# A change to a kernel

A Trainium2 kernel in raw Bass. Each change is traced through the code before it is run; then its result is given, and at the end why.

## The inputs

From the reference program:

~~~python
D_MODEL = 1024
BATCH = 1
SEQ = 256
DEPTH = 1
HEAD_DIM = 64
D_MIX = D_MODEL
N_HEADS_A = (D_MIX // 2) // HEAD_DIM
N_KV_A = 2
N_HEADS_B = (D_MIX // 2) // HEAD_DIM
DILATED_CONFIGS = ((128, 1), (512, 4), (2048, 16))
Q_BLOCK = 128
GRID_W = 64
ROPE_THETA = 10000.0
D_FF = 2816
EPS = 1e-6
NEG_INF = -1e30
A_Q = N_HEADS_A * HEAD_DIM
A_KV = N_KV_A * HEAD_DIM
B_QKV = N_HEADS_B * HEAD_DIM
QKV_COLS = A_Q + 2 * A_KV + 3 * B_QKV
QKV_SPLITS = (A_Q, A_Q + A_KV, A_Q + 2 * A_KV, A_Q + 2 * A_KV + B_QKV, A_Q + 2 * A_KV + 2 * B_QKV)
DEPTH_2 = 2
RG_WIDTH = 512
RG_HEADS = 8
RG_HEAD_DIM = RG_WIDTH // RG_HEADS
RG_CONV = 4
RG_C = 8.0
SB_HEADS = 8
SB_HEAD_DIM = 64
SB_WIDTH = SB_HEADS * SB_HEAD_DIM
SB_QBLOCK = 128
AB_IN = 2 * RG_WIDTH + 3 * SB_WIDTH
AB_MIX = RG_WIDTH + SB_WIDTH
S5_WIDTH = 512
S5_GROUP = 16
S5_GROUPS = S5_WIDTH // S5_GROUP
S5_STATE = 64
MOBA_HEADS = 4
MOBA_HEAD_DIM = 128
MOBA_WIDTH = MOBA_HEADS * MOBA_HEAD_DIM
MOBA_BLOCK = 256
MOBA_TOPK = 3
def setup_inputs(seed=0):
    out = dict(first_inputs(seed))
    for name, value in second_inputs(seed + 1).items():
        if name != "x":
            out[name + "_2"] = value
    return out
def setup_inputs(seed=0):
    import zlib
    import numpy as np
    out = dict(_drawn_inputs(seed))
    spreads = {}
    factors = {'ffn1_post_g': 3.761,
     'mix_post_g': 3.157,
     'q_norm_g': 5.809,
     'k_norm_g': 5.641,
     'ffn2_pre_g': 5.547,
     'ffn2_post_g': 7.597,
     'ab_norm_2': 8.0,
     'ab_conv_b_2': 4.82,
     'ab_gate_a_b_2': 29.134,
     'ab_gate_x_b_2': 24.065,
     'cd_norm_2': 124.736,
     'cd_lam_re_2': 64.0,
     'cd_lam_im_2': 37.76,
     'cd_log_dt_2': 45.064,
     'cd_b_re_2': 53.344,
     'cd_b_im_2': 51.032,
     'cd_c_re_2': 54.144,
     'cd_c_im_2': 52.552,
     'cd_glu_b_2': 200.0,
     'ffn_norm_2': 21.382,
     'final_norm_2': 192.588}
    for name, (base, spread) in spreads.items():
        noise = np.random.default_rng([zlib.crc32(name.encode()), seed]).standard_normal(out[name].shape)
        drawn = base * np.exp(spread * noise) if base else spread * noise
        out[name] = __import__('jax').numpy.asarray(drawn.astype(out[name].dtype))
    for name, factor in factors.items():
        out[name] = (out[name] * factor).astype(out[name].dtype)
    return out
~~~

## The kernel

This version passes the check below. Parts that the changes do not touch are left out, as marked.

~~~python
from contextlib import ExitStack
import math
import numpy as np
import concourse.bass as bass
from concourse import mybir
F32 = mybir.dt.float32
F32R = mybir.dt.float32r
ACT = mybir.ActivationFunctionType
ALU = mybir.AluOpType
AX = mybir.AxisListType
P = 128
SEQ = 256
TT = SEQ // P
D = 1024
KC = D // P
FF = 2816
FCH = FF // P
# ... lines 18 to 20 left out
GU = 2 * KC * P
N_NORM = 7
# ... lines 23 to 43 left out
COL_EPS = COL_HALFPI + 1
N_COLS = COL_EPS + 2
MIX_IN = (9, 10, 8)
MIX_OUT = 4
# ... lines 48 to 57 left out
FFN_ITEM = [part_base("ffn", n) for n in range(4)]
MIX_ITEM = [part_base("mix", n) for n in range(3)]
N_ITEMS = FFN_ITEM[3] + FCH
UNITS = [sum(MIX_IN[:m]) + MIX_OUT * m for m in range(4)]
# ... lines 62 to 64 left out
    def mark(self, instruction):
        self.count += 1
        instruction.then_inc(self.sem, 1)
    def done(self, engine):
        engine.wait_ge(self.sem, self.count)
def build(nc, a):
    with ExitStack() as ctx:
# ... lines 72 to 76 left out
        hT = [sb("hT_" + part, [P, KC, SEQ], F32R) for part in ("high", "low")]
        gu_raw = sb("gu_raw", [P, 2, GU])
        dn_raw = sb("dn_raw", [P, 2, D])
        gu = [sb("gu_" + part, [P, 2, GU], F32R) for part in ("high", "low")]
# ... lines 81 to 83 left out
        sil_s, prod_s = ffn_s[:, 0:2, :], ffn_s[:, 2:4, :]
        gpost = sb("gpost", [P, 2, D])
        ident = sb("ident", [P, P])
# ... lines 87 to 94 left out
        TABLES = 11008
        chw = sb("chw", [P, 8, SEQ])[:, :, :]
        scratch = sb("scratch", [P, TABLES + 2 * S5_TILES * SEQ])
        ps = ctx.enter_context(nc.psum_tensor("ps", [P, 8 * 512], F32))
        def bank(i, n=1):
            return ps[:, i * 512:(i + n) * 512]
        at, limit = [0], [TABLES + 2 * S5_TILES * SEQ]
        def take(n):
            at[0] += n
            assert at[0] <= limit[0], at[0]
            return scratch[:, at[0] - n:at[0]]
# ... lines 106 to 112 stand in the diff
        qkg = take(4 * HD).rearrange("p (k d) -> p k d", k=4)
# ... lines 114 to 119 left out
        vA = take(TT * P).rearrange("p (t n) -> p t n", t=TT)
        vB = take(TT * 512).rearrange("p (t n) -> p t n", t=TT)
        raw = take(2 * 512).rearrange("p (r n) -> p r n", r=2)
# ... lines 123 to 135 left out
        qS = take(4 * SEQ).rearrange("p (c s) -> p c s", c=4)
        kS = take(4 * SEQ).rearrange("p (c s) -> p c s", c=4)
        vS = take(TT * 512).rearrange("p (t n) -> p t n", t=TT)
        xc = take(4 * SEQ).rearrange("p (c s) -> p c s", c=4)
        after = at[0]
        xr = take(4 * (SEQ + 3)).rearrange("p (c s) -> p c s", c=4)
        gg = ffn_s
# ... lines 143 to 153 left out
        uT = take(4 * SEQ).rearrange("p (c s) -> p c s", c=4)
        qM = take(4 * SEQ).rearrange("p (c s) -> p c s", c=4)
        kM = take(4 * SEQ).rearrange("p (c s) -> p c s", c=4)
        vM = take(TT * 512).rearrange("p (t n) -> p t n", t=TT)
        yT = take(4 * SEQ).rearrange("p (c s) -> p c s", c=4)
        after = at[0]
# ... lines 160 to 165 left out
        st = {n: small[:, 160 + 2 * k:162 + 2 * k + 2 * (n in ("ss", "pss"))] for k, n in
# ... lines 167 to 173 left out
            return cols[:, k:k + n]
# ... lines 175 to 181 stand in the diff
            "psq_done", "pstd_ready", "gained", "x_ready", "final_ready",
            "proj_done", "proj_free", "raw_ready", "qkvar_ready", "qkstd_ready", "xn_ready", "t2_ready",
# ... lines 184 to 192 left out
        gu_loaded = [s["gu_loaded0"], s["gu_loaded1"]]
        dn_loaded = [s["dn_loaded0"], s["dn_loaded1"]]
        def loaded(item):
            return 16 * (item // 2 + 1)
# ... lines 197 to 201 left out
        def wait_used(engine, g):
            for f in range(4):
                if FFN_ITEM[f] <= g < FFN_ITEM[f] + FCH:
                    engine.wait_ge(s["up_ready"], FCH * f + g - FFN_ITEM[f] + 1)
            for m in range(3):
                if MIX_ITEM[m] <= g < MIX_ITEM[m] + MIX_IN[m] + MIX_OUT:
                    engine.wait_ge(s["proj_done"], UNITS[m] + g - MIX_ITEM[m] + 1)
        def wait_out(engine, p, t):
            if t == 0:
                engine.wait_ge(s["mix_tt0" if p % 2 else "ffn_tt0"], p // 2 + 1)
            elif p % 2 == 0:
                engine.wait_ge(s["down_done"], FCH * (p // 2 + 1))
            else:
                engine.wait_ge(s["proj_done"], UNITS[p // 2 + 1])
# ... lines 216 to 223 stand in the diff
            if r == 2:
                return kTA.unsqueeze(1)
            dst, u = {0: (qT[0], 0), 1: (qT[0], 1), 3: (qT[1], 0), 4: (qT[1], 1), 5: (kTB, 0),
# ... lines 227 to 236 left out
        for pair in range(8):
            for e in range(2):
                half = slice(64 * e, 64 * e + 64)
# ... lines 240 to 256 left out
        @block.sync
# ... lines 258 to 263 stand in the diff
                sp_.dma_start(gu_raw[:, slot, :], a["wgu"][g]).then_inc(gu_loaded[slot], 16)
            def load_dn(d, slot, guard=True):
# ... lines 266 to 272 stand in the diff
                load_gu(g, g % 2, guard=g >= 2)
# ... lines 274 to 290 left out
            for q in range(2 * TT):
                t, hs = q // 2, slice(q % 2 * 512, q % 2 * 512 + 512)
                sp_.wait_ge(s["final_ready"], q + 1)
                sp_.dma_start(a["out"][:, t, hs], postw[:, t, hs]).then_inc(s["out_stored"], 16)
            sp_.wait_ge(s["out_stored"], 16 * 2 * TT)
        @block.tensor
# ... lines 297 to 316 stand in the diff
                            if k == 0:
# ... lines 318 to 324 left out
                    i.then_inc(s["gate_ready" if w == 0 else "up_ready"], 1)
# ... lines 326 to 337 left out
                i.then_inc(s["down_done"], 1)
# ... lines 339 to 344 stand in the diff
                    for h in range(2):
                        gate_up(h, (base + h) % 2, r * 2 + (base + h), r * 2 + (G0 + h))
                        down(1 - h, r * 2 + (G0 + h - 1))
                down(1, G0 + FCH - 1, stop=True)
            def project(m, v, n, feature):
                item = MIX_ITEM[m] + v
                sl = item % 2
                pe.wait_ge(s["gu_split"], item + 1)
# ... lines 353 to 368 left out
            def project_out(m, ready):
                for u in range(MIX_OUT):
                    item = MIX_ITEM[m] + MIX_IN[m] + u
# ... lines 372 to 386 left out
            def attention(heads):
                first, last = heads[0]["a"], heads[-1]["a"]
                for step in range(first, last + 4):
# ... lines 390 to 412 left out
                    if first <= e <= last:
# ... lines 414 to 417 left out
                        for kt in range(TT):
                            i = nc.tensor.matmul(h["o"], h["v"][:, kt, :],
# ... lines 420 to 425 stand in the diff
            for v in range(9):
# ... lines 427 to 444 left out
            ffn(1, 2)
# ... lines 446 to 451 stand in the diff
                for c in range(4):
                    i = nc.tensor.matmul(bank(4 + 2 * w, 2)[:, c * SEQ:(c + 1) * SEQ], gbd[:, w, c, :],
# ... lines 454 to 497 left out
            transposes(4)
# ... lines 499 to 504 stand in the diff
            def s5_in(j):
# ... lines 506 to 547 left out
        def _(act):
            step = Step(s["act_step"])
            for name, dst in (("ident", ident[:, :]), ("cols", cols[:, :])):
                act.dma_start(dst, a[name]).then_inc(s["early_loaded"], 16)
            def first_constants():
# ... lines 553 to 556 left out
                for name, dst in (("biasB", biasB[:, :, :]), ("axial", axial[:, :, :, :]),
                                  ("qkg", qkg[:, :, :]), ("rope_b", rope_b[:, :, :, :, :])):
                    act.dma_start(dst, a[name]).then_inc(s["late_loaded"], 16)
            def first_exps():
                act.wait_ge(s["s5c_loaded"], 16)
                step.mark(nc.scalar.activation(lam["e"], col(COL_LAM, 4), ACT.Abs))
                nc.scalar.activation(s5s["dt"], col(COL_LDT, S5_TILES), ACT.Exp).then_inc(s["exp_dt"], 1)
                nc.scalar.activation(s5c[:, 2, :], s5c[:, 2, :], ACT.Exp).then_inc(s["exp_dt"], 1)
# ... lines 565 to 570 stand in the diff
                nc.scalar.activation(gu[0][:, g % 2, :], gu_raw[:, g % 2, :], ACT.Copy) \
                  .then_inc(s["gu_high"], 1)
            def dn_high_first(f):
                act.wait_ge(dn_loaded[0], loaded(FCH * f))
                nc.scalar.activation(dn[0][:, 0, :], dn_raw[:, 0, :], ACT.Copy).then_inc(s["dn_high"], 1)
# ... lines 576 to 583 stand in the diff
                        elif half == 0:
                            act.wait_ge(s["x_loaded%d" % t], 16)
                        hs = slice(half * 512, (half + 1) * 512)
                        k = 2 * t + half
                        nc.scalar.activation(postw[:, t, hs], x[:, t, hs], ACT.Square,
                                             accum_out=st["ss"][:, k:k + 1]).then_inc(s["sq_done"], 1)
                        act.wait_ge(s["sq_done"], 4 * n + k + 1)
                        if half == 0:
                            step.mark(nc.scalar.activation(st["mean0"][:, t:t + 1], st["ss"][:, k:k + 1],
                                                           ACT.Identity, scale=1.0 / D, bias=col(COL_EPS)))
                    step.done(act)
                    nc.scalar.activation(st["std"][:, t:t + 1], st["ss"][:, k:k + 1], ACT.Sqrt,
                                         scale=1.0 / D, bias=st["mean0"][:, t:t + 1]) \
                      .then_inc(s["std_ready"], 1)
            def norm_out(n):
                for c in range(KC):
                    act.wait_ge(s["hT_psum"], 4 * n + c // 2 + 1)
                    nc.scalar.activation(hT[0][:, c, :], bank(4 + c // 2)[:, c % 2 * SEQ:(c % 2 + 1) * SEQ],
                                         ACT.Copy, scale=col(COL_GAIN + n * KC + c)) \
                      .then_inc(s["hT_high"], 1)
            def ffn(f, side={}):
                base, G0 = FFN_ITEM[f], FCH * f
# ... lines 606 to 615 stand in the diff
                        if not static or G0 + i > 0:
                            act.wait_ge(s["down_done"], plain(G0))
                        nc.scalar.activation(dn[0][:, 1 - h, :], dn_raw[:, 1 - h, :], ACT.Copy) \
                          .then_inc(s["dn_high"], 1)
                    sl = (base + i) % 2
                    if not static or base + i + 2 < N_ITEMS:
                        act.wait_ge(gu_loaded[sl], arrived(base + 2))
                        act.wait_ge(s["up_ready"], plain(G0 + 1))
                        nc.scalar.activation(gu[0][:, sl, :], gu_raw[:, sl, :], ACT.Copy) \
                          .then_inc(s["gu_high"], 1)
# ... lines 626 to 628 left out
                for i in range(2, FCH, 2):
# ... lines 630 to 635 left out
                    for k in (i, i + 1):
                        step_of(k)
# ... lines 638 to 648 stand in the diff
            def next_splits(f):
# ... lines 650 to 652 left out
            def post(p):
                c = 1.0 if p % 2 else 4.0
                warm_sqrt()
                for t in range(TT):
                    wait_out(act, p, t)
                    for half in range(2):
# ... lines 659 to 665 stand in the diff
                            step.mark(nc.scalar.activation(
                                st["pmean0"][:, t:t + 1], st["pss"][:, k:k + 1], ACT.Identity,
                                scale=c / D, bias=col(COL_EPS + (p % 2 == 0))))
                    step.done(act)
                    nc.scalar.activation(st["pstd"][:, t:t + 1], st["pss"][:, k:k + 1], ACT.Sqrt,
                                         scale=c / D, bias=st["pmean0"][:, t:t + 1]) \
                      .then_inc(s["pstd_ready"], 1)
            def attention(heads):
                first, last = heads[0]["a"], heads[-1]["a"]
                for e in range(first, last + 4):
# ... lines 676 to 687 left out
                    if first <= g <= last:
# ... lines 689 to 692 left out
                        nc.scalar.activation(h["pT"], bank(3 + g % 2), ACT.Copy).then_inc(s["pt_ready"], 1)
                    g = e - 3
                    if first <= g <= last and heads[g - first]["heads_out"] is not None:
                        act.wait_ge(s["v_done"], g + 1)
# ... lines 697 to 713 stand in the diff
                nc.scalar.activation(rope_dst(r), bank(4 + r % 2)[:, 0:n * SEQ]
                                     .rearrange("p (c q) -> p c q", q=SEQ), ACT.Copy) \
                  .then_inc(s["ropT_evac"], 1)
            for v in range(9):
                if v < 7:
                    gu_high(MIX_ITEM[0] + v + 2)
                    if v >= 2:
                        act.wait_ge(s["rop_ready"], v - 1)
# ... lines 722 to 731 stand in the diff
                        nc.scalar.activation(qk["std"][:, 0:nh], qk["var"][:, 0:nh], ACT.Sqrt) \
# ... lines 733 to 736 left out
                    rope_in_out(v - 1)
# ... lines 738 to 747 stand in the diff
                if half == 0:
# ... lines 749 to 755 left out
            def s5_coefficients():
# ... lines 757 to 762 left out
                nc.scalar.activation(chw[:, 3, :], chw[:, 3, :], ACT.Sin, bias=col(COL_HALFPI), scale=-1.0) \
                  .then_inc(s["s5_trig"], 1)
# ... lines 765 to 782 stand in the diff
                step.mark(nc.scalar.activation(rga[:, c, :], rgate[:, c, :], ACT.Exp,
                                               scale=lam["neg8"][:, c:c + 1]))
            step.done(act)
# ... lines 786 to 796 stand in the diff
                act.wait_ge(s["rg_y"], c + 1)
                nc.scalar.activation(hT[0][:, c, :], xc[:, c, :], ACT.Copy).then_inc(s["rg_high"], 1)
# ... lines 799 to 813 left out
            for b in range(4):
                act.wait_ge(s["t_ready"], b + 1)
                nc.scalar.activation(zs[:, b, :, :], zs[:, b, :, :], ACT.Exp).then_inc(s["w_ready"], 1)
                if b:
# ... lines 818 to 838 stand in the diff
                act.wait_ge(s["y_sum"], c + 1)
                nc.scalar.activation(yT[:, c, :], yT[:, c, :], ACT.Gelu_apprx_tanh).then_inc(s["y_gelu"], 1)
# ... lines 841 to 844 left out
            for c in range(4):
                act.wait_ge(s["s5_y"], c + 1)
# ... lines 847 to 855 stand in the diff
            norm(7)
        @block.vector
# ... lines 858 to 863 stand in the diff
            def out_splits(m):
# ... lines 865 to 872 left out
            def low_of(c, src, name, value, done):
# ... lines 874 to 886 stand in the diff
                    nc.vector.scalar_tensor_tensor(
                        hT[1][:, c, :], bank(4 + c // 2)[:, c % 2 * SEQ:(c % 2 + 1) * SEQ],
                        col(COL_GAIN + n * KC + c), hT[0][:, c, :], ALU.mult, ALU.subtract) \
                      .then_inc(s["hT_low"], 1)
            def norm_final():
                dve.wait_ge(s["gpost_final"], 16)
                for t in range(TT):
                    dve.wait_ge(s["std_ready"], TT * N_NORM + t + 1)
                    rinv = st["rinv"][:, t:t + 1]
# ... lines 896 to 902 left out
            def ffn(f, side={}):
                base, G0 = FFN_ITEM[f], FCH * f
# ... lines 905 to 915 stand in the diff
                        dve.wait_ge(s["down_done"], plain(G0 - 1))
                    nc.vector.tensor_copy(act_s[0][:, h, :], prod_s[:, h, :]).then_inc(s["act_high"], 1)
                    dve.wait_ge(s["act_high"], plain(G0 + 1))
                    nc.vector.tensor_tensor(act_s[1][:, h, :], prod_s[:, h, :], act_s[0][:, h, :],
                                            ALU.subtract).then_inc(s["act_ready"], 1)
                    if not static or i < FCH - 1:
                        dve.wait_ge(s["dn_high"], plain(G0 + 2))
# ... lines 923 to 926 left out
                    if not static or base + i + 2 < N_ITEMS:
                        dve.wait_ge(s["gu_high"], plain(base + 3))
# ... lines 929 to 945 left out
            def post_normed(p):
# ... lines 947 to 956 left out
                for t in range(TT):
                    dve.wait_ge(s["pstd_ready"], TT * p + t + 1)
                    rinv = st["prinv"][:, t:t + 1]
                    step.mark(nc.vector.reciprocal(rinv, st["pstd"][:, t:t + 1]))
                    dve.wait_ge(s["gained"], 4 * p + 2 * t + 2)
                    step.done(dve)
                    for half in range(2):
# ... lines 964 to 972 stand in the diff
                    for half in range(2):
# ... lines 974 to 983 stand in the diff
                    if e == first and heads[0]["bias"] is not None:
                        dve.wait_ge(s["biasM_loaded"], 16)
                    if e <= last:
# ... lines 987 to 994 left out
                            nc.vector.tensor_scalar(stat[:, n_, 0:2], stat[:, n_, 0:2], -h["scale"], None,
                                                    ALU.mult).then_inc(s["max_ready"], 1)
                        else:
                            if e >= first + 2 and heads[e - first - 2]["bias"] is not None:
                                dve.wait_ge(s["p_ready"], e - 1)
                            for t in range(TT):
                                step.mark(nc.vector.tensor_tensor_reduce(
                                    out=h["exp_in"][:, t * SEQ:(t + 1) * SEQ],
                                    in0=scores[:, t * SEQ:(t + 1) * SEQ], in1=h["bias"][:, t, :],
                                    scale=h["scale"], scalar=-3e38, op0=ALU.add, op1=ALU.max,
# ... lines 1005 to 1019 left out
                    if first <= g <= last and heads[g - first]["heads_out"] is not None:
                        src, c = heads[g - first]["heads_out"]
# ... lines 1022 to 1036 stand in the diff
                    nh = tab.shape[3]
                    for t in range(TT):
# ... lines 1039 to 1045 left out
            nc.vector.reciprocal(lam["den"], lam["den"]).then_inc(s["lam_rden"], 1)
            dve.wait_ge(s["s5_arg"], 1)
            nc.vector.reciprocal(s5c[:, 2, :], chw[:, 4, :]).then_inc(s["s5_rden"], 1)
            def flat(tab):
                return tab.rearrange("p t h d -> p (t h d)")
            for r in range(7):
# ... lines 1052 to 1054 left out
                src = raw[:, r % 2, 0:w]
# ... lines 1056 to 1058 left out
                if r < 3:
# ... lines 1060 to 1075 left out
                    src = xn1[:, 0:w]
# ... lines 1077 to 1084 left out
            for v in (7, 8):
                gu_low(MIX_ITEM[0] + v + 2)
            attention(heads1)
# ... lines 1088 to 1099 stand in the diff
                step.mark(nc.vector.tensor_scalar(xc[:, c, :], xr[:, c, 0:SEQ], col(COL_CONV + c),
                                                  col(COL_CONVB + c), ALU.mult, ALU.add))
            for tap in range(1, 4):
                step.done(dve)
                for c in range(4):
                    i = nc.vector.scalar_tensor_tensor(xc[:, c, :], xr[:, c, tap:tap + SEQ],
                                                       col(COL_CONV + 4 * tap + c), xc[:, c, :],
                                                       ALU.mult, ALU.add)
                    if tap < 3:
# ... lines 1109 to 1116 stand in the diff
            step.done(dve)
            step.mark(nc.vector.scalar_tensor_tensor(rgate[:, :, :], asq, 1.0, rgate[:, :, :],
                                                     ALU.add, ALU.mult))
# ... lines 1120 to 1126 stand in the diff
            step.done(dve)
# ... lines 1128 to 1140 stand in the diff
                return bank(STICK_BANK[b], 2).rearrange("p (e q) -> p e q", e=2)[:, :, 0:384]
# ... lines 1142 to 1163 left out
            for b in range(2, 4):
                low_of(4 + b, bank(STICK_OUT[b])[:, 0:SEQ], "sbo_high", b + 1, "sbo_done")
# ... lines 1166 to 1175 stand in the diff
            def s5_modulate(j):
# ... lines 1177 to 1179 left out
                bu = bank(4 + j % 2).rearrange("p (h s) -> p h s", h=2)
                nc.vector.tensor_tensor(pc[:, j % 2, :, :], bu, both(tabC, j), ALU.mult) \
# ... lines 1182 to 1189 stand in the diff
                    s5_modulate(j + 1)
# ... lines 1191 to 1193 left out
                for h in range(2):
                    nc.vector.tensor_tensor_scan(zz[:, j % 2, h, :],
# ... lines 1196 to 1203 stand in the diff
                                               bank(6, 2)[:, c * SEQ:(c + 1) * SEQ], ALU.mult, ALU.add) \
# ... lines 1205 to 1212 left out
            attention(heads2)
# ... lines 1214 to 1219 stand in the diff
            norm_final()
# ... lines 1221 to 1372 left out
    wgu = np.concatenate([
        ffn_gu(w["ffn1_w_gate"][0], w["ffn1_w_up"][0]),
        mix_gu([qa, qkv[:, 512:], wo]),
        ffn_gu(w["ffn2_w_gate"][0], w["ffn2_w_up"][0]),
        mix_gu([ab, w["ab_w_out_2"][0]]),
        ffn_gu(w["ffn_w_gate_2"][0], w["ffn_w_up_2"][0]),
# ... lines 1379 to 1463 left out
~~~

## The check

Each version is built for the chip and then run in the instruction-level simulator with its race detector on. The run must end, and the outputs must be finite and agree with the reference within bounds. A version can fail by a data race, a semaphore race, a deadlock, NaN or inf, wrong values, a read of memory that it has not written, or a refusal by the build. The simulator fills memory that was never written with NaN and refuses most reads of bytes that still belong to an earlier tile.

## Change 1, to the kernel above

~~~diff
--- before.py
+++ after.py
@@ -106,7 +106,7 @@
         postw = scratch[:, 0:2 * D].rearrange("p (t n) -> p t n", t=TT)
         tabS = scratch[:, TABLES:TABLES + S5_TILES * SEQ].rearrange("p (j t) -> p j t", t=SEQ)
         tabC = scratch[:, TABLES + S5_TILES * SEQ:].rearrange("p (j t) -> p j t", t=SEQ)
-        diag = prod_s[:, 0, :].rearrange("p (t m) -> p t m", t=TT)
+        rB = scratch[:, TABLES - 2304:TABLES - 2048]
         at[0] = 2 * D
         biasB = take(TT * SEQ).rearrange("p (t k) -> p t k", t=TT)
         axial = take(2 * TT * HD).rearrange("p (k t d) -> p k t d", k=2, t=TT)
@@ -175,7 +175,9 @@
         s = {n: sem(n) for n in [
             "x_loaded0", "x_loaded1", "early_loaded", "s5c_loaded", "late_loaded", "ab_loaded", "cd_loaded",
             "biasM_loaded", "gu_loaded0", "gu_loaded1", "dn_loaded0", "dn_loaded1", "gpost_loaded", "gpost_ffn2", "gpost_final", "out_stored",
-            "sq_done", "std_ready", "diag_ready", "hT_psum", "hT_high", "hT_low",
+            "first_loaded", "first_high", "first_low",
+            "sq_done", "std_ready", "rinv_ready", "rB_psum", "rB_ready", "hT_psum", "hT_high", "hT_low",
+            "gate_scaled", "up_scaled", "gelu_done", "vfree",
             "gu_high", "gu_split", "dn_high", "dn_split",
             "gate_ready", "up_ready", "silu_ready", "prod_done", "act_high", "act_ready", "down_done",
             "ffn_tt0", "mix_tt0",
@@ -216,8 +218,17 @@
         def wait_unit(engine, m, j):
             if m == 0 and j < 7:
                 engine.wait_ge(s["raw_ready"], j + 1)
+            elif m == 0:
+                engine.wait_ge(s["proj_free"], j - 6)
+            elif m == 1:
+                if j < 8:
+                    engine.wait_ge(s["vfree"], j + 1)
+                else:
+                    engine.wait_ge(s["proj_free"], j - 5)
+            elif j < 6:
+                engine.wait_ge(s["vfree"], j + 9)
             else:
-                engine.wait_ge(s["proj_free"], (j - 6, j + 3, j + 13)[m])
+                engine.wait_ge(s["proj_free"], j - 1)
         def rope_heads(r):
             return 2 if r == 2 else 4
         def rope_dst(r):
@@ -258,6 +269,8 @@
         def _(sp_):
             for t in range(TT):
                 sp_.dma_start(x[:, t, :], a["x"][:, t, :]).then_inc(s["x_loaded%d" % t], 16)
+            sp_.dma_start(gu_raw[:, 0, 0:GU // 2], a["wgu"][0, :, 0:GU // 2]).then_inc(s["first_loaded"], 16)
+            sp_.dma_start(gu_raw[:, 0, GU // 2:], a["wgu"][0, :, GU // 2:]).then_inc(s["gu_loaded0"], 16)
             def load_gu(g, slot, guard=True):
                 if guard:
                     sp_.wait_ge(s["gu_split"], g - 1)
@@ -266,7 +279,7 @@
                 if guard:
                     sp_.wait_ge(s["dn_split"], d - 1)
                 sp_.dma_start(dn_raw[:, slot, :], a["wdn"][d]).then_inc(dn_loaded[slot], 16)
-            for g in range(4):
+            for g in range(1, 4):
                 if g == 2:
                     for d in range(2):
                         load_dn(d, d, guard=False)
@@ -297,20 +310,35 @@
         def _(pe):
             def transposes(n):
                 for t in range(TT):
-                    pe.wait_ge(s["diag_ready"], TT * n + t + 1)
                     for c in range(KC):
+                        if n == 0 and c == 0:
+                            pe.wait_ge(s["x_loaded%d" % t], 16)
+                        elif n > 0 and c % 4 == 0:
+                            pe.wait_ge(s["x_ready"], 4 * (n - 1) + 2 * t + c // 4 + 1)
                         at_ = (c % 2) * SEQ + t * P
-                        i = nc.tensor.matmul(bank(4 + c // 2)[:, at_:at_ + P], x[:, t, c * P:(c + 1) * P],
-                                             diag[:, t, :], start=True, stop=True)
+                        i = nc.tensor.transpose(bank(4 + c // 2)[:, at_:at_ + P], x[:, t, c * P:(c + 1) * P],
+                                                ident[:, :])
                         if t == 1 and c % 2 == 1:
                             i.then_inc(s["hT_psum"], 1)
+            def broadcast_rinv(k, b):
+                pe.wait_ge(s["rinv_ready"], TT * (0, 2, 3, 4, 5, 6)[k] + TT)
+                for t in range(TT):
+                    i = nc.tensor.matmul(bank(b)[:, t * P:(t + 1) * P],
+                                         st["rinv"][:, t:t + 1].broadcast_to([P, P]), ident[:, :],
+                                         start=True, stop=True)
+                i.then_inc(s["rB_psum"], 1)
             def wait_hT(n, k):
                 pe.wait_ge(s["hT_low"], KC * n + k + 1)
             def gate_up(h, sl, item, G, first=None):
-                pe.wait_ge(s["gu_split"], item + 1)
+                if first == 0:
+                    pe.wait_ge(s["first_low"], 1)
+                else:
+                    pe.wait_ge(s["gu_split"], item + 1)
                 if not isinstance(G, int) or G >= 2:
                     pe.wait_ge(s["prod_done"], G - 1)
                 for w in range(2):
+                    if first == 0 and w == 1:
+                        pe.wait_ge(s["gu_split"], item + 1)
                     for k in range(KC):
                         if first is not None and w == 0:
                             wait_hT(first, k)
@@ -339,6 +367,7 @@
             def ffn(f, n):
                 base, G0 = FFN_ITEM[f], FCH * f
                 gate_up(0, base % 2, base, G0, first=n)
+                broadcast_rinv((0, None, 1, None, 3, None, 5)[n], 0)
                 gate_up(1, 1 - base % 2, base + 1, G0 + 1)
                 down(0, G0, start=True)
                 with pe.Fori(1, FCH // 2) as r:
@@ -420,6 +449,7 @@
                                                  h["pT"][:, kt * SEQ:(kt + 1) * SEQ],
                                                  start=kt == 0, stop=kt == TT - 1)
                         i.then_inc(s["v_done"], 1)
+            pe.wait_ge(s["early_loaded"], 32)
             transposes(0)
             ffn(0, 0)
             transposes(1)
@@ -446,6 +476,8 @@
             transposes(3)
             for v in range(4):
                 project(1, v, 3, True)
+                if v == 0:
+                    broadcast_rinv(2, 7)
             pe.wait_ge(s["conv_done"], 4)
             pe.wait_ge(s["ab_loaded"], 48)
             for w in range(2):
@@ -499,6 +531,7 @@
             ffn(2, 4)
             transposes(5)
             project(2, 0, 5, True)
+            broadcast_rinv(4, 7)
             project(2, 1, 5, True)
             wait_unit(pe, 2, 1)
             pe.wait_ge(s["bb_ready"], 4)
@@ -565,6 +598,14 @@
                 step.done(act)
                 nc.scalar.activation(lam["e"], lam["e"], ACT.Exp, scale=-1.0).then_inc(s["lam_e"], 1)
             def gu_high(g):
+                if g == 0:
+                    act.wait_ge(s["first_loaded"], 16)
+                    nc.scalar.activation(gu[0][:, 0, 0:GU // 2], gu_raw[:, 0, 0:GU // 2], ACT.Copy) \
+                      .then_inc(s["first_high"], 1)
+                    act.wait_ge(gu_loaded[0], loaded(0))
+                    nc.scalar.activation(gu[0][:, 0, GU // 2:], gu_raw[:, 0, GU // 2:], ACT.Copy) \
+                      .then_inc(s["gu_high"], 1)
+                    return
                 if g >= 2:
                     wait_used(act, g - 2)
                 act.wait_ge(gu_loaded[g % 2], loaded(g))
@@ -576,8 +617,8 @@
             def warm_sqrt():
                 step.mark(nc.scalar.activation(st["warm"][:, 0:1], col(COL_HALFPI), ACT.Sqrt))
                 step.done(act)
-            def norm(n):
-                for t in range(TT):
+            def norm(n, tiles=range(TT)):
+                for t in tiles:
                     for half in range(2):
                         if n > 0:
                             act.wait_ge(s["x_ready"], 4 * (n - 1) + 2 * t + half + 1)
@@ -606,10 +647,8 @@
                 def step_of(i, r=None):
                     plain, arrived = during(i, r)
                     h, static = i % 2, r is None
-                    act.wait_ge(s["gate_ready"], plain(G0 + 1))
-                    if not static or G0 + i >= 2:
-                        act.wait_ge(s["prod_done"], plain(G0 - 1))
-                    nc.scalar.activation(sil_s[:, h, :], bank(4 + h)[:, 0:SEQ], ACT.Silu) \
+                    act.wait_ge(s["gate_scaled"], plain(G0 + 1))
+                    nc.scalar.activation(sil_s[:, h, :], sil_s[:, h, :], ACT.Silu) \
                       .then_inc(s["silu_ready"], 1)
                     if not static or i < FCH - 1:
                         act.wait_ge(dn_loaded[1 - h], arrived(G0 + 1))
@@ -638,11 +677,13 @@
                         if k in side:
                             side[k]()
                     first = i + 2
-            def evacuate(m, v, dst, func=ACT.Copy):
+            def evacuate(m, v, dst):
                 gu_high(MIX_ITEM[m] + v + 2)
                 act.wait_ge(s["proj_done"], UNITS[m] + v + 1)
-                src = bank(v % 4).rearrange("p (h s) -> p h s", h=2)
-                nc.scalar.activation(dst, src, func).then_inc(s["proj_free"], 1)
+                for t in range(TT):
+                    i = nc.scalar.activation(dst[:, t, :], bank(v % 4)[:, t * SEQ:(t + 1) * SEQ], ACT.Copy,
+                                             scale=st["rinv"][:, t:t + 1])
+                i.then_inc(s["proj_free"], 1)
             def out_splits(m):
                 for u in range(MIX_OUT - 1):
                     gu_high(MIX_ITEM[m] + MIX_IN[m] + u + 2)
@@ -659,7 +700,8 @@
                         k = 2 * t + half
                         if half == 1:
                             act.wait_ge(s["gained"], 4 * p + k)
-                        nc.scalar.activation(bank(4 + k), bank(k), ACT.Square,
+                        nc.scalar.activation(hT[1][:, 2 * k:2 * k + 2, :],
+                                             bank(k).rearrange("p (a b) -> p a b", a=2), ACT.Square,
                                              accum_out=st["pss"][:, k:k + 1]).then_inc(s["psq_done"], 1)
                         act.wait_ge(s["psq_done"], 4 * p + k + 1)
                         if half == 0:
@@ -697,17 +739,18 @@
                         src, c = heads[g - first]["heads_out"]
                         nc.scalar.activation(hT[0][:, c, :], src, ACT.Copy).then_inc(s["o_high"], 1)
             act.wait_ge(s["early_loaded"], 32)
+            gu_high(0)
+            norm_out(0)
             warm_sqrt()
             norm(0)
-            gu_high(0)
-            norm_out(0)
             gu_high(1)
             next_splits(0)
             first_constants()
             ffn(0, {2: first_exps})
             post(0)
-            norm(1)
+            norm(1, (0,))
             norm_out(1)
+            norm(1, (1,))
             def rope_in_out(r):
                 act.wait_ge(s["ropT_psum"], r + 1)
                 n = rope_heads(r) // 2
@@ -722,10 +765,15 @@
                     act.wait_ge(s["proj_done"], v + 1)
                     w = rope_heads(v) * HD
                     src = bank(v % 4).rearrange("p (t n) -> p t n", t=TT)
-                    if v == 2:
-                        nc.scalar.activation(vA, src[:, :, P:2 * P], ACT.Copy)
-                    nc.scalar.activation(raw[:, v % 2, 0:TT * w].rearrange("p (t n) -> p t n", t=TT),
-                                         src[:, :, 0:w], ACT.Copy).then_inc(s["raw_ready"], 1)
+                    if v == 0:
+                        act.wait_ge(s["rinv_ready"], 4)
+                    for t in range(TT):
+                        if v == 2:
+                            nc.scalar.activation(vA[:, t, :], src[:, t, P:2 * P], ACT.Copy,
+                                                 scale=st["rinv"][:, t:t + 1])
+                        i = nc.scalar.activation(raw[:, v % 2, t * w:(t + 1) * w], src[:, t, 0:w], ACT.Copy,
+                                                 scale=st["rinv"][:, t:t + 1])
+                    i.then_inc(s["raw_ready"], 1)
                     if v < 3:
                         nh = TT * rope_heads(v)
                         act.wait_ge(s["qkvar_ready"], v + 1)
@@ -738,10 +786,11 @@
             attention(heads1)
             out_splits(0)
             post(1)
-            norm(2)
+            norm(2, (0,))
+            norm_out(2)
+            norm(2, (1,))
             for name, dst in (("tri", tri), ("mask", mask), ("gbd", gbd)):
                 act.dma_start(dst, a[name]).then_inc(s["ab_loaded"], 16)
-            norm_out(2)
             next_splits(1)
             def trig_tables(jb, half):
                 tS, tC = tabS[:, 4 * jb:4 * jb + 4, :], tabC[:, 4 * jb:4 * jb + 4, :]
@@ -765,18 +814,22 @@
             ffn(1, {2: s5_coefficients} | {FCH - 10 + 2 * jb + half: (lambda jb=jb, half=half: trig_tables(jb, half))
                     for jb in range(4) for half in range(2)})
             post(2)
-            norm(3)
+            norm(3, (0,))
             norm_out(3)
+            norm(3, (1,))
             for v in range(2):
-                evacuate(1, v, xr[:, 2 * v:2 * v + 2, 3:])
+                gu_high(MIX_ITEM[1] + v + 2)
             for v in range(2, 4):
-                evacuate(1, v, gg[:, 2 * (v % 2):2 * (v % 2) + 2, :], ACT.Gelu_apprx_tanh)
+                gu_high(MIX_ITEM[1] + v + 2)
+                act.wait_ge(s["vfree"], v + 1)
+                gv = gg[:, 2 * (v % 2):2 * (v % 2) + 2, :]
+                nc.scalar.activation(gv, gv, ACT.Gelu_apprx_tanh).then_inc(s["gelu_done"], 1)
             act.wait_ge(s["gates_done"], 1)
             for w, dst, bias in ((0, rgate, COL_BA), (1, igate, COL_BX)):
                 for c in range(4):
                     step.mark(nc.scalar.activation(dst[:, c, :], bank(4 + 2 * w, 2)[:, c * SEQ:(c + 1) * SEQ],
                                                    ACT.Sigmoid, bias=col(bias + c)))
-            evacuate(1, 4, qS[:, 0:2, :])
+            gu_high(MIX_ITEM[1] + 4 + 2)
             step.done(act)
             act.wait_ge(s["lam_s"], 1)
             for c in range(4):
@@ -786,11 +839,11 @@
             for c in range(4):
                 nc.scalar.activation(rgate[:, c, :], rgate[:, c, :], ACT.Tanh,
                                      scale=lam["pos8"][:, c:c + 1]).then_inc(s["rg_act"], 1)
-            evacuate(1, 5, qS[:, 2:4, :])
+            gu_high(MIX_ITEM[1] + 5 + 2)
             act.wait_ge(s["rg_q"], 1)
             nc.scalar.activation(rgate[:, :, :], rgate[:, :, :], ACT.Sqrt).then_inc(s["rg_sqrt"], 1)
-            evacuate(1, 6, kS[:, 0:2, :])
-            evacuate(1, 7, kS[:, 2:4, :])
+            gu_high(MIX_ITEM[1] + 6 + 2)
+            gu_high(MIX_ITEM[1] + 7 + 2)
             for v in range(8, 10):
                 evacuate(1, v, vS[:, :, (v % 2) * SEQ:(v % 2 + 1) * SEQ])
             for c in range(4):
@@ -818,21 +871,21 @@
                     stick_high(b - 1)
             stick_high(3)
             out_splits(1)
+            norm_out(4)
             warm_sqrt()
             norm(4)
             act.dma_start(cc[:, 0:2, :, :], a["cc"]).then_inc(s["cd_loaded"], 16)
             act.dma_start(glu, a["glu"]).then_inc(s["cd_loaded"], 16)
-            norm_out(4)
             next_splits(2)
             ffn(2)
+            norm_out(5)
             warm_sqrt()
             norm(5)
-            norm_out(5)
             for v in range(8):
-                u = v % 2
-                dst = ((uT, qM, kM)[v // 2][:, 2 * u:2 * u + 2, :] if v < 6
-                       else vM[:, :, u * SEQ:(u + 1) * SEQ])
-                evacuate(2, v, dst)
+                if v < 6:
+                    gu_high(MIX_ITEM[2] + v + 2)
+                else:
+                    evacuate(2, v, vM[:, :, (v % 2) * SEQ:(v % 2 + 1) * SEQ])
             act.wait_ge(s["s5_scan"], 2 * S5_TILES)
             act.dma_start(biasM, a["biasM"]).then_inc(s["biasM_loaded"], 16)
             for c in range(4):
@@ -847,9 +900,9 @@
                 nc.scalar.activation(hT[0][:, c, :], yT[:, c, :], ACT.Copy).then_inc(s["s5_high"], 1)
             attention(heads2)
             out_splits(2)
+            norm_out(6)
             warm_sqrt()
             norm(6)
-            norm_out(6)
             next_splits(3)
             ffn(3)
             warm_sqrt()
@@ -858,6 +911,14 @@
         def _(dve):
             step = Step(s["dve_step"])
             def gu_low(g):
+                if g == 0:
+                    dve.wait_ge(s["first_high"], 1)
+                    nc.vector.tensor_tensor(gu[1][:, 0, 0:GU // 2], gu_raw[:, 0, 0:GU // 2],
+                                            gu[0][:, 0, 0:GU // 2], ALU.subtract).then_inc(s["first_low"], 1)
+                    dve.wait_ge(s["gu_high"], 1)
+                    nc.vector.tensor_tensor(gu[1][:, 0, GU // 2:], gu_raw[:, 0, GU // 2:],
+                                            gu[0][:, 0, GU // 2:], ALU.subtract).then_inc(s["gu_split"], 1)
+                    return
                 dve.wait_ge(s["gu_high"], g + 1)
                 nc.vector.tensor_tensor(gu[1][:, g % 2, :], gu_raw[:, g % 2, :], gu[0][:, g % 2, :],
                                         ALU.subtract).then_inc(s["gu_split"], 1)
@@ -874,13 +935,14 @@
                 dve.wait_ge(s[name], value)
                 nc.vector.tensor_tensor(hT[1][:, c, :], src, hT[0][:, c, :], ALU.subtract) \
                   .then_inc(s[done], 1)
-            def norm_tile(n, t):
-                dve.wait_ge(s["std_ready"], TT * n + t + 1)
-                rinv = st["rinv"][:, t:t + 1]
-                step.mark(nc.vector.reciprocal(rinv, st["std"][:, t:t + 1]))
-                step.done(dve)
-                nc.vector.tensor_scalar(diag[:, t, :], ident[:, :], rinv, None, ALU.mult) \
-                  .then_inc(s["diag_ready"], 1)
+            def norm_rows(n):
+                for t in range(TT):
+                    dve.wait_ge(s["std_ready"], TT * n + t + 1)
+                    nc.vector.reciprocal(st["rinv"][:, t:t + 1], st["std"][:, t:t + 1]).then_inc(s["rinv_ready"], 1)
+            def row_scale(k, b):
+                dve.wait_ge(s["rB_psum"], k + 1)
+                nc.vector.tensor_copy(rB[:, :], bank(b)[:, 0:SEQ]).then_inc(s["rB_ready"], 1)
+                dve.wait_ge(s["rB_ready"], k + 1)
             def norm_low(n):
                 for c in range(KC):
                     dve.wait_ge(s["hT_high"], KC * n + c // 2 * 2 + 2)
@@ -905,11 +967,19 @@
                 def step_of(i, r=None):
                     plain, arrived = during(i, r)
                     h, static = i % 2, r is None
-                    dve.wait_ge(s["silu_ready"], plain(G0 + 1))
+                    dve.wait_ge(s["gate_ready"], plain(G0 + 1))
+                    if static and i == 0:
+                        row_scale((0, 1, 3, 5)[f], 0)
+                    nc.vector.tensor_tensor(sil_s[:, h, :], bank(4 + h)[:, 0:SEQ], rB[:, :], ALU.mult) \
+                      .then_inc(s["gate_scaled"], 1)
                     dve.wait_ge(s["up_ready"], plain(G0 + 1))
                     if not static or G0 + i >= 2:
                         dve.wait_ge(s["act_ready"], plain(G0 - 1))
-                    nc.vector.tensor_tensor(prod_s[:, h, :], sil_s[:, h, :], bank(6 + h)[:, 0:SEQ],
+                    nc.vector.tensor_tensor(prod_s[:, h, :], rB[:, :], bank(6 + h)[:, 0:SEQ], ALU.mult) \
+                      .then_inc(s["up_scaled"], 1)
+                    dve.wait_ge(s["silu_ready"], plain(G0 + 1))
+                    dve.wait_ge(s["up_scaled"], plain(G0 + 1))
+                    nc.vector.tensor_tensor(prod_s[:, h, :], sil_s[:, h, :], prod_s[:, h, :],
                                             ALU.mult).then_inc(s["prod_done"], 1)
                     dve.wait_ge(s["prod_done"], plain(G0 + 1))
                     if not static or G0 + i >= 2:
@@ -964,9 +1034,6 @@
                         hs = halves[half]
                         nc.vector.scalar_tensor_tensor(x[:, t, hs], postw[:, t, hs], rinv, x[:, t, hs],
                                                        ALU.mult, ALU.add).then_inc(s["x_ready"], 1)
-                        if (t, half) == (1, 0):
-                            norm_tile(p + 1, 0)
-                norm_tile(p + 1, 1)
             def post_plain(p):
                 for t in range(TT):
                     wait_out(dve, p, t)
@@ -974,10 +1041,6 @@
                         hs = slice(half * 512, (half + 1) * 512)
                         nc.vector.tensor_tensor(x[:, t, hs], x[:, t, hs], bank(2 * t + half), ALU.add) \
                           .then_inc(s["x_ready"], 1)
-                        if (t, half) == (1, 0) and p + 1 < N_NORM:
-                            norm_tile(p + 1, 0)
-                if p + 1 < N_NORM:
-                    norm_tile(p + 1, 1)
             def attention(heads):
                 first, last = heads[0]["a"], heads[-1]["a"]
                 for e in range(first, last + 4):
@@ -1022,15 +1085,15 @@
                         done = c + 1 if first == 0 else 8 + c - 3
                         low_of(c, src, "o_high", done, "o_ready")
             dve.wait_ge(s["early_loaded"], 32)
-            for t in range(TT):
-                norm_tile(0, t)
             gu_low(0)
             norm_low(0)
+            norm_rows(0)
             gu_low(1)
             next_splits(0)
             ffn(0)
             post_normed(0)
             norm_low(1)
+            norm_rows(1)
             dve.wait_ge(s["late_loaded"], 64)
             for tab, g in ((rope_q, 0), (rope_k, 2)):
                 for part in range(2):
@@ -1088,12 +1151,21 @@
             out_splits(0)
             post_normed(1)
             norm_low(2)
+            norm_rows(2)
             next_splits(1)
             ffn(1)
             post_normed(2)
             norm_low(3)
+            norm_rows(3)
+            def evacuate(m, v, dst):
+                dve.wait_ge(s["proj_done"], UNITS[m] + v + 1)
+                nc.vector.tensor_tensor(dst, bank(v % 4).rearrange("p (h s) -> p h s", h=2),
+                                        rB[:, :].unsqueeze(1).broadcast_to([P, 2, SEQ]), ALU.mult) \
+                  .then_inc(s["vfree"], 1)
+                gu_low(MIX_ITEM[m] + v + 2)
+            row_scale(2, 7)
             for v in range(2):
-                gu_low(MIX_ITEM[1] + v + 2)
+                evacuate(1, v, xr[:, 2 * v:2 * v + 2, 3:])
             wait_unit(dve, 1, 1)
             dve.wait_ge(s["zeroed"], 1)
             for c in range(4):
@@ -1109,8 +1181,9 @@
                         step.mark(i)
                     else:
                         i.then_inc(s["conv_done"], 1)
-            for v in range(2, 5):
-                gu_low(MIX_ITEM[1] + v + 2)
+            for v in range(2, 4):
+                evacuate(1, v, gg[:, 2 * (v % 2):2 * (v % 2) + 2, :])
+            evacuate(1, 4, qS[:, 0:2, :])
             dve.wait_ge(s["rg_act"], 4)
             asq = xr[:, :, 0:SEQ]
             step.mark(nc.vector.tensor_tensor(asq, rga[:, :, :], rga[:, :, :], ALU.mult))
@@ -1120,7 +1193,7 @@
             step.done(dve)
             nc.vector.tensor_scalar(rgate[:, :, :], rgate[:, :, :], 1e-34, None, ALU.max) \
               .then_inc(s["rg_q"], 1)
-            gu_low(MIX_ITEM[1] + 5 + 2)
+            evacuate(1, 5, qS[:, 2:4, :])
             dve.wait_ge(s["rg_sqrt"], 1)
             dve.wait_ge(s["rg_ix"], 1)
             step.mark(nc.vector.tensor_tensor(rgate[:, :, :], rgate[:, :, :], igate[:, :, :], ALU.mult))
@@ -1128,13 +1201,13 @@
             for c in range(4):
                 step.mark(nc.vector.tensor_tensor_scan(xc[:, c, :], rga[:, c, :], rgate[:, c, :], 0.0,
                                                        ALU.mult, ALU.add))
-            gu_low(MIX_ITEM[1] + 6 + 2)
+            evacuate(1, 6, kS[:, 0:2, :])
             step.done(dve)
-            wait_unit(dve, 1, 3)
+            dve.wait_ge(s["gelu_done"], 2)
             for c in range(4):
                 nc.vector.tensor_tensor(xc[:, c, :], xc[:, c, :], gg[:, c, :], ALU.mult) \
                   .then_inc(s["rg_y"], 1)
-            gu_low(MIX_ITEM[1] + 7 + 2)
+            evacuate(1, 7, kS[:, 2:4, :])
             dve.wait_ge(s["rg_y"], 4)
             dve.wait_ge(s["ab_loaded"], 48)
             def both_banks(b):
@@ -1166,10 +1239,12 @@
             out_splits(1)
             post_plain(3)
             norm_low(4)
+            norm_rows(4)
             next_splits(2)
             ffn(2)
             post_plain(4)
             norm_low(5)
+            norm_rows(5)
             dve.wait_ge(s["trig"], 8)
             def both(tab, j):
                 return tab[:, j, :].unsqueeze(1).broadcast_to([P, 2, SEQ])
@@ -1182,8 +1257,9 @@
                   .then_inc(s["s5_mod"], 1)
                 nc.vector.tensor_tensor(pw[:, j % 2, :, :], bu, both(tabS, j), ALU.mult) \
                   .then_inc(s["s5_mod"], 1)
+            row_scale(4, 7)
             for v in range(2):
-                gu_low(MIX_ITEM[2] + v + 2)
+                evacuate(2, v, uT[:, 2 * v:2 * v + 2, :])
             s5_modulate(0)
             for j in range(S5_TILES):
                 if j + 1 < S5_TILES:
@@ -1196,8 +1272,11 @@
                                                  s5s["mag"][:, j:j + 1].broadcast_to([P, SEQ]),
                                                  pc[:, j % 2, h, :], 0.0, ALU.mult, ALU.add) \
                       .then_inc(s["s5_scan"], 1)
-                if j % 2 == 0 and 2 <= j < 14:
-                    gu_low(MIX_ITEM[2] + j // 2 + 3)
+                v = j // 2 + 1
+                if j % 2 == 0 and 2 <= v < 6:
+                    evacuate(2, v, (qM, kM)[v // 2 - 1][:, 2 * (v % 2):2 * (v % 2) + 2, :])
+                elif j % 2 == 0 and 6 <= v < 8:
+                    gu_low(MIX_ITEM[2] + v + 2)
             dve.wait_ge(s["y_done"], S5_TILES)
             for c in range(4):
                 nc.vector.scalar_tensor_tensor(yT[:, c, :], uT[:, c, :], col(COL_DSKIP + c),
@@ -1214,6 +1293,7 @@
             out_splits(2)
             post_plain(5)
             norm_low(6)
+            norm_rows(6)
             next_splits(3)
             ffn(3)
             post_plain(6)
~~~

### Trace

1. Hunks in order.
- Names: `diag` goes; `rB` is `scratch` columns 8704..8959. New semaphores; `wait_unit` counts `vfree` and `proj_free`.
- SP: item 0 of `gu_raw` arrives in two halves.
- PE: `transposes` uses `ident`; `broadcast_rinv` writes bank 0 in ffn or bank 7 in mixes 1 and 2; `gate_up` has a `first == 0` branch.
- ACT: split `gu_high(0)`; `norm` by tile, moved around `norm_out`; Silu in place; `rinv` as scale on token-major evacuations; `post` puts its squares in `hT[1]`; in-place Gelu.
- DVE: split `gu_low(0)`; `norm_rows`, `row_scale`; FFN scaling by `rB`; evacuation of feature-major units.

2. Arithmetic. `hT` is now x^T times gain, with no 1/std. In `broadcast_rinv`, out[m,n] = sum over k of rinv[k]·ident[k,n] = rinv[n], the same on all partitions, in column t·128+n. Feature-major results have tokens in columns, so `rB` is the right multiplier. Token-major units (mix 0, `vS`, `vM`) have tokens in partitions, so `scale=st["rinv"][:, t:t+1]` is right. Conv, Silu and Gelu come after scaling. The fp32 transpose has fp32 output in PSUM, and every matmul of the broadcast has `start=True`.

3. Broadcast counts. Index k gives n = 0,2,3,4,5,6 and waits for `rinv_ready` of 2, 6, 8, 10, 12, 14. `norm_rows(n)` brings the count to 2n+2, which agrees. PE issues k=0,1 (ffn), 2 (mix 1), 3 (ffn), 4 (mix 2), 5 (ffn); DVE consumes `(0,1,3,5)[f]`, 2 and 4 in that order.

4. Is bank 0 or 7 still in use at the broadcast? Bank 0 was last read by the preceding post; `rinv_ready` follows `std_ready`, which follows `x_ready` of both tiles. The next writer is `down`, whose input `act_s` is made by DVE after `row_scale`. Bank 7 held transposed chunks 6 and 7; `project(1, 0, 3, True)` precedes the broadcast, and its first-use waits lie in omitted lines, but `rinv_ready` 8 alone suffices: `norm_rows(3)` stands after `norm_low(3)` on DVE, and `norm_low` waits for `hT_high`. Gates write bank 7 only after `conv_done`, later than `row_scale(2, 7)`. In mix 2 `wait_unit(pe, 2, 1)` means `vfree` 10, again after `row_scale(4, 7)`.

5. Is `rinv` overwritten too early? For mix 0 ACT waits `rinv_ready` 4. `norm_rows(2)` waits `std_ready` 5, which ACT increments after every mix 0 evacuation; the Trainium skill's PSUM page gives ScalarE a strict FIFO queue. The PE readers are covered by `rB_psum`, which DVE has already waited on.

6. First load. First half raises `first_loaded` to 16, second raises `gu_loaded0` to 16 = `loaded(0)`. ACT makes both high halves, DVE both low halves; `first_low` is 1 and `gu_split` is 1. PE runs w=0 after `first_low`, and w=1 after `gu_split` 1. `load_gu(2)` waits `gu_split` 1, after both halves were read. This needs the gate weights in the first half; `ffn_gu` is left out.

7. Startup. PE waits `early_loaded` 32 for `ident` and `x_loaded` per tile. ACT runs `gu_high(0)`, `norm_out(0)`, `norm(0)`; DVE runs `gu_low(0)`, `norm_low(0)`, `norm_rows(0)`, `gu_low(1)`. PE stops in the broadcast until `norm_rows(0)`, which needs only ACT's `norm(0)`. No cycle.

8. Transposes against readers. For n>0, c=0 and c=4 wait `x_ready` 4(n-1)+2t+1 and +2, matching DVE's t, half order. Tile 0 may be transposed into banks 4..7 while ACT still squares tile 1. The old output `bank(4 + k)` would meet that write; the new output is `hT[1]`, so those banks are free.

9. Does `post` overwrite `hT[1]` while PE reads it? After an ffn, `ffn_tt0` comes from the down phase, after all gate_up matmuls, and the tensor engine page says MATMULs complete in program order. After mix 0 (p=1), `mix_tt0` may precede tile 1 matmuls of the last output unit. Tile 0's squares write chunks 0..3. An item of 2048 columns over four units fits two K chunks by 1024 outputs, so the last unit would read chunks 6 and 7, and tile 1's squares to chunks 4..7 wait for full `proj_done`. The body of `project_out` is left out, so this is a fit rather than a proof. Next, `norm_low` writes `hT[1]` after `hT_psum`, which follows `x_ready`, `pstd_ready` and the squares.

10. FFN step, i=0, middle, last. DVE waits `gate_ready`, writes `sil_s[h]` = bank(4+h)·rB, raises `gate_scaled`; ACT applies Silu in place; DVE meanwhile waits `act_ready` for i-2, writes `prod_s[h]`, then waits `silu_ready` and `up_scaled` before multiplying. `sil_s[h]` of i-2 was consumed by DVE, which waited `prod_done` of i-2. PE reuses banks 4+h and 6+h after `prod_done` ≥ G-1, later than both reads. The first trip's `row_scale` waits `rB_ready` before `rB` is read. Each VectorE instruction has at most one PSUM input.

11. Mix 1 counts. `vfree` runs 1..8 for j<8; `proj_free` is 1,2 in mix 0, then 3,4 for j=8,9 (j-5). Mix 2 gives `vfree` 9..14 (j+9) and `proj_free` 5,6 (j-1). All agree.

12. Mix 1 deadlock? DVE evac 0 and 1 need units 0 and 1 and ACT's `gu_high` of items 2 and 3, each waiting for `proj_done` and `gu_loaded`. Conv then frees the gates. Evac 2 raises `vfree` 3 before `gu_low(4)`, so ACT's Gelu proceeds; likewise 3. Evac 4 needs item 4, already split, and bank 0, free at `vfree` 1; its `gu_low(6)` needs ACT past the sigmoids, which need only `gates_done`. ACT issues `gu_high(7)` before it waits `rg_q`, and DVE raises `rg_q` before evac 5. Items 8 and 9 need units 6 and 7, whose splits come from evac 4 and 5. `gelu_done` 2 guards `gg`. No cycle.

13. Mix 2: j=2,4,6,8 give v=2..5 and items v+2=4..7; j=10 and 12 give items 8 and 9, the former j//2+3. The evac wait on `proj_done` was already implied through `gu_high`, so that wait adds no new edge.

14. Moved norms write `postw`, columns 0..2047. DVE reaches its evacuations only after `norm_rows`, hence after both tiles' squares. The tile's own `postw` was consumed before `x_ready`.

15. Does another view cover `rB`'s 8704..8959? Mix 1 needs it through evac 7, mix 2 until j=8. The start offsets and several `take` lines are left out, so it cannot be added up; the constants in place put nothing visible there.

16. Weighing. No printed line gives a fault. The riskiest new access is `post(1)` into `hT[1]`, closed by chunks 0..3 for tile 0 and `proj_done` for tile 1, with the `rB` placement second. The forecast is a pass, with those two unseen layouts as the residual risk.

Verdict before the run: it passes the check (chance of passing: 75 in 100).

### Result

The version failed with a data race.

~~~text
RaceCondition: Single-core race (core 0)
WRITE(hT_low) without proper synchronization with prior op READ(hT_low) which is PE instruction #2110, but this WRITE is only synchronized with PE instructions through #2108.
Prior Instruction I-1551 :  PE Matmult out=[dt.float32@ps_set+1792:[[4096, 128], [1, 256]]] in=[dt.float32r@gu_high_set:[[4096, 128], [1, 256]], dt.float32r@hT_low_set+128:[[2048, 128], [1, 128]]] start_tensor_calc=False stop_tensor_calc=False tile_size=(128, 128) tile_position=(0, 0) 
Current Instruction I-4540 : ACT Activation wait:S[mix_tt0]>=1 out=[dt.float32r@hT_low_set:[[2048, 128], [1, 512]], dt.float32@small_set+170:[[256, 128], [1, 1]]] in=[dt.float32@ps_set:[[4096, 128], [1, 512]], 0, 1, 0] func=ActivationFunctionType.Square  update:S[psq_done]++1
~~~

## Trying a fix

ACT's Square in `post(1)`, after `mix_tt0` 1, writes columns 0..511 of `hT_low`; PE #2110 reads columns 128..255, and the write is ordered only through #2108. The read is chunk 0, tokens of tile 1, and its output at `ps` 1792 is columns 256..511 of bank 3: an output unit likely covers 256 outputs over every K chunk, not two chunks by 1024 as step 9 fitted. So the last unit's tile 1 matmuls still need chunks 0..3 when tile 0's squares arrive. The new `hT[1]` destination set it off. Tile 0 needs a destination free at `mix_tt0` and released before the transposes: `bank(4 + k)` is both, through `pstd_ready` and `x_ready`. Tile 1 keeps `hT[1]`, since full `proj_done` precedes it. Waiting for all units would cost tile 0 its early start.

~~~diff
--- before.py
+++ after.py
@@ -701,5 +701,7 @@
                         if half == 1:
                             act.wait_ge(s["gained"], 4 * p + k)
-                        nc.scalar.activation(hT[1][:, 2 * k:2 * k + 2, :],
+                        squares = (bank(4 + k).rearrange("p (a b) -> p a b", a=2) if t == 0
+                                   else hT[1][:, 2 * k:2 * k + 2, :])
+                        nc.scalar.activation(squares,
                                              bank(k).rearrange("p (a b) -> p a b", a=2), ACT.Square,
                                              accum_out=st["pss"][:, k:k + 1]).then_inc(s["psq_done"], 1)
~~~

Tile 0's squares touch only banks 4 and 5, as in the passing version. Their old readers finish before `ffn_tt0` or `mix_tt0`, and the next transposes wait for `x_ready`, which follows `pstd_ready` and those squares. Tile 1's squares touch chunks 4..7 after every matmul of the part. No count or space changes. What remains is a second fault that the race hid, chiefly another scratch view over `rB`, whose neighbours are not printed. Chance of passing: 82 in 100.

The patched version passed the check.

The pass confirms that tile 0's squares in banks 4 and 5 and tile 1's in `hT[1]` are ordered; the patched version was not run on a chip. The patch cures the fault: PE's operand is no longer the destination at `mix_tt0`. It takes back the new destination for tile 0 only, and keeps tile 0's early start. Holding both tiles for `proj_done` would also mend it, with more order. The message shows a 256-column output that reads chunk 0; that a unit covers every K chunk remained a reading of left-out lines.

## Why change 1 failed

The deciding rule comes from the message, and the Trainium skill's architecture page agrees: engines run independently, and unsynchronised access to the same memory is a real hazard. Of PE's own matmuls, a signal on a matmul covers only those PE issued up to it. Before the change the target, `bank(4 + k)`, was neither read nor written by the tile 1 matmuls still to come, so `mix_tt0` sufficed there. On a chip the result can be wrong sums, depending on timing; not run.

The trace in hindsight. Step 9 asked the right question and closed it with a guess: "An item of 2048 columns over four units fits two K chunks by 1024 outputs, so the last unit would read chunks 6 and 7". It never tested the other fit, 256 outputs by eight K chunks.

The printed code favours that one. `mix_gu([qa, qkv[:, 512:], wo])` packs the output weight with the input weights. Input units are 256 columns over all of K: `QKV_COLS` is 2304 = 9 × 256 and `AB_IN` is 2560 = 10 × 256, matching the 9 and 10 in `MIX_IN`. With `wait_out` holding tile 1 for `proj_done` but tile 0 only for `mix_tt0`, the clash with chunk 0 follows.

Step 16 repeated the guess as what "closed" the access and said "No printed line gives a fault". The `rB` placement, ranked second, is unchanged in the patched version, which passed.

To carry over. When a throwaway output moves from PSUM into a matmul operand's buffer, check that the writer's wait covers every matmul that still has to read the bytes it overwrites, including the next token tile's. Derive which K chunks each unit reads from how the weights are packed, not from a size that fits two layouts.
